# A change to a kernel

A Trainium2 kernel in raw Bass. Each change is traced through the code before it is run; then its result is given, and at the end why.

## The inputs

From the reference program:

~~~python
D_MODEL = 2048
BATCH = 1
SEQ = 256
DEPTH = 1
DEC_BATCH = 8
DEC_SEQ = 1
PAST_LEN = 2048
PAGE_SIZE = 128
S5_WIDTH = D_MODEL // 2
S5_GROUP = 16
S5_GROUPS = S5_WIDTH // S5_GROUP
S5_STATE = 64
HG_WIDTH = D_MODEL // 2
HG_HEAD_DIM = 128
HG_HEADS = HG_WIDTH // HG_HEAD_DIM
HG_CHUNK = 64
SPLIT_SIZES = (S5_WIDTH, HG_WIDTH, HG_WIDTH, HG_WIDTH, HG_WIDTH, D_MODEL, D_MODEL)
IN_COLS = sum(SPLIT_SIZES)
SPLIT_POINTS = tuple(np.cumsum(SPLIT_SIZES)[:-1].tolist())
N_GROUPS = 4
EXPERTS_PER_GROUP = 8
N_EXPERTS = N_GROUPS * EXPERTS_PER_GROUP
TOP_K = 2
D_EXPERT = 256
PLE_DIM = 256
DEEPNORM_ALPHA = (2 * DEPTH) ** 0.25
DEEPNORM_BETA = (8 * DEPTH) ** -0.25
LN_EPS = 1e-5
RMS_EPS = 1e-6
DT_MIN = 1e-3
DT_MAX = 1e-1
kernel_name = "s5_hgrn2_gated_parallel_hiermoe_decoder_step"
F32 = jnp.float32
~~~

The reference program's inputs, by name, type and shape:

~~~text
x_prompt: float32 [1, 256, 2048]
x_sample: float32 [8, 1, 2048]
p_prompt: float32 [1, 1, 256, 256]
p_sample: float32 [1, 8, 1, 256]
state_s5_re: float32 [1, 8, 64, 64]
state_s5_im: float32 [1, 8, 64, 64]
state_hgrn: float32 [1, 8, 8, 128, 128]
w_in: float32 [1, 2048, 9216]
s5_lambda_re: float32 [1, 64, 64]
s5_lambda_im: float32 [1, 64, 64]
s5_log_dt: float32 [1, 64]
s5_b_re: float32 [1, 64, 64, 16]
s5_b_im: float32 [1, 64, 64, 16]
s5_c_re: float32 [1, 64, 16, 64]
s5_c_im: float32 [1, 64, 16, 64]
s5_d: float32 [1, 1024]
s5_w_glu: float32 [1, 1024, 1024]
hg_lower_bounds: float32 [1, 1024]
hg_norm_gain: float32 [1, 128]
w_branch_a: float32 [1, 1024, 2048]
w_branch_b: float32 [1, 1024, 2048]
w_out: float32 [1, 2048, 2048]
ln1_gain: float32 [1, 2048]
ln1_bias: float32 [1, 2048]
w_group_router: float32 [1, 2048, 4]
b_group_router: float32 [1, 4]
w_expert_router: float32 [1, 2048, 32]
b_expert_router: float32 [1, 32]
w_exp_gate: float32 [1, 32, 2048, 256]
w_exp_up: float32 [1, 32, 2048, 256]
w_exp_down: float32 [1, 32, 256, 2048]
w_ple_proj: float32 [1, 256, 2048]
w_ple_gate: float32 [1, 2048, 2048]
ln2_gain: float32 [1, 2048]
ln2_bias: float32 [1, 2048]
~~~

## The kernel

This version passes the check below. Parts that the changes do not touch are left out, as marked.

~~~python
from contextlib import ExitStack
import numpy as np
import concourse.bass as bass
from concourse import mybir
F32 = mybir.dt.float32
F32R = mybir.dt.float32r
I32 = mybir.dt.int32
U32 = mybir.dt.uint32
ALU = mybir.AluOpType
ACT = mybir.ActivationFunctionType
AX_X = mybir.AxisListType.X
P = 128
D = 2048
KD = D // P
T = 256
NB = 8
NT = T + NB
# ... lines 18 to 24 left out
NEXP = GROUPS * EPG
RM = 10
FIXED = 4
# ... lines 28 to 40 stand in the diff
C_MASK = C_RS + 512
C_END = C_MASK + 8 * 128
def shape_constants():
# ... lines 44 to 62 left out
BLK_IN, BLK_GLU, BLK_BB, BLK_BA, BLK_O, BLK_END = 0, 18, 20, 24, 28, 32
N_IN, N_GLU, N_BB, N_BA, N_O, N_END = 0, 72, 76, 84, 92, 108
# ... lines 65 to 69 left out
def build(nc, t, outs):
# ... lines 71 to 73 left out
    R_XT = R_CONST + 17920
    R_Z = R_XT + KD * NT * 4
# ... lines 76 to 79 left out
    R_AR = R_HI + RH * 8192
    assert R_AR + 59520 <= end
    used_const = [R_CONST]
    def at(name, off, shape, dt=F32):
        return nc.alloc_sbuf_tensor_at(name, shape, dt, offset=off)
    def const(name, shape, dt=F32):
        size = 4
        for s in shape[1:]:
            size *= s
        off = used_const[0]
        used_const[0] = off + (size + 31) // 32 * 32
        assert used_const[0] <= R_XT, name
        return at(name, off, shape, dt)
    ident = const("ident", [P, 128])
    lowtri = const("lowtri", [P, 128])
    iota = const("iota", [P, 128])
    ones = const("ones", [P, 128])
# ... lines 97 to 117 left out
    rstd = const("rstd", [P, 3])
    nmr = const("nmr", [P, 3])
# ... lines 120 to 181 left out
    YAL = at("YAL", R_AR + 3 * ZSZ, [P, KW, NT], F32R)
    YBH = at("YBH", R_AR + 4 * ZSZ, [P, KW, NT], F32R)
    YBL = at("YBL", R_AR + 5 * ZSZ, [P, KW, NT], F32R)
# ... lines 185 to 191 stand in the diff
    ptok = at("ptok", R_AR + 52416, [P, 3, 256])
    HT = at("HT", R_XT, [P, KD, NT])
    plebuf = at("plebuf", sigtmp_at, [P, 4, NT])
    atok = at("atok", R_Z, [P, 3, D])
    hH = at("hH", R_AR + 24576, [P, 2, KD, 128], F32R)
    hL = at("hL", R_AR, [P, 2, KD, 128], F32R)
    hS = at("hS", R_AR + 52384, [P, KD, 128], F32R)
# ... lines 199 to 204 left out
    Xg = at("Xg", R_Z + 24576, [P, KD, 256])
# ... lines 206 to 212 left out
    logT = at("logT", R_Z + 40960, [36, NT])
# ... lines 214 to 240 left out
    total = at("total", o + 3584, [P, NEXP])
    choice = at("choice", o + 3712, [P, 2, 3, NEXP])
    spot = at("spot", o + 4480, [P, 2, 3, NEXP])
# ... lines 244 to 249 stand in the diff
    rank = const("rank", [P, 3, NEXP])
    flagf = const("flagf", [P, 2])
    flag = const("flag", [P, 1], I32)
    order = const("order", [P, NEXP], I32)
    with ExitStack() as ctx:
        def sem(name):
            return ctx.enter_context(nc.semaphore(name))
        bank = [ctx.enter_context(nc.psum_tensor(f"bank{n}", [P, 512], F32)) for n in range(8)]
# ... lines 258 to 260 left out
        ln_ld, p_ld, r_ld, ln2_ld = sem("ln1_loaded"), sem("p_loaded"), sem("router_loaded"), sem("ln2_loaded")
        landed = [sem(f"chunk_landed{s}") for s in range(RD)]
        m_land = [sem(f"expert_chunk_landed{n}") for n in range(RM)]
        hi_done, lo_done, chunk_used = sem("high_done"), sem("low_done"), sem("chunk_used")
        acc_ready = sem("tile_summed")
        acc_read = [sem(f"bank{m}_read") for m in range(4)]
        sig_ready = sem("sigmoid_ready")
        misc_ready = sem("side_bank_ready")
        misc_read = {b: sem(f"side_bank{b}_read") for b in (4, 5, 6, 7)}
        chain = sem("vector_chain")
        xh_done, xt_done = sem("x_high_done"), sem("x_split_done")
        a_hi, a_lo, a_raw = sem("act_high"), sem("act_low"), sem("act_raw")
        s_ones = sem("ones_set")
# ... lines 274 to 283 left out
        h_kts, h_blk, h_new = sem("hg_k_decayed"), sem("hg_v_spread"), sem("hg_state_new")
        h_stq = [sem("hg_state_in0"), sem("hg_state_in1")]
        h_sto = [sem("hg_state_out0"), sem("hg_state_out1")]
# ... lines 287 to 295 stand in the diff
        oh_ready, sel_ready, flag_ready = sem("groups_chosen"), sem("selection_ready"), sem("flag_ready")
        order_ready = sem("expert_order_ready")
        ple_sum, ple_sig = sem("ple_gate_summed"), sem("ple_sigmoid_done")
# ... lines 299 to 305 stand in the diff
        final_vectors = sem("final_vectors_there")
        f_var, f_sq, f_nmr, f_norm = (sem("final_variance"), sem("final_deviation"), sem("final_scalars"),
# ... lines 308 to 310 left out
        def chunk(n):
            def view(w, kq, cb, nk, nc_):
# ... lines 313 to 335 left out
        misc = {}
# ... lines 337 to 339 left out
        def ple_places(cb, kqs):
            for kq in kqs:
                m_at["pg", cb, kq] = len(m_size)
                m_size.append(16)
            if 3 in kqs:
                m_at["pp", cb] = len(m_size)
                m_size.append(16)
        def down_places(rnd, g):
            for h in range(2):
# ... lines 349 to 355 stand in the diff
                    for i in range(len(experts)):
                        m_at["g", rnd, g, s, i] = len(m_size)
                        m_size.append(32)
                    if rnd == 0 and g in PLE_AT:
                        ple_places(PLE_AT[g], PLE_SLICE.get(s, ()))
# ... lines 361 to 365 left out
        def gate_up_done(eng, rnd, g):
            eng.wait_ge(m_used, m_at["g", rnd, g, 3, len(PLANS[rnd][g]) - 1] + 1)
        def down_done(eng, rnd, g, h):
            eng.wait_ge(m_used, m_at["d", rnd, g, h, len(PLANS[rnd][g]) - 1] + 1)
        def group_before(rnd, g):
            return (rnd, g - 1) if g else (rnd - 1, len(PLANS[rnd - 1]) - 1)
        def by_k(x):
            return x.rearrange("p (k f) -> p k f", k=KD)
        def by_feature(x):
            return x.rearrange("p (k f) -> p f k", k=KD)
        def side_read(eng, name):
            n, b, use = misc[name]
            eng.wait_ge(misc_read[b], use)
        def summed(eng, blk, m):
# ... lines 380 to 382 left out
            for b0, n0, kqs in ((BLK_O, N_O, 4), (BLK_BA, N_BA, 2), (BLK_BB, N_BB, 2),
                                (BLK_GLU, N_GLU, 2), (BLK_IN, N_IN, 4)):
                if blk >= b0:
                    eng.wait_ge(chunk_used, n0 + kqs * (blk - b0 + 1))
# ... lines 387 to 389 left out
        def _(pe):
            ring = [4, 5, 6, 7]
            def side(name):
                b = ring[0]
                ring.append(ring.pop(0))
                uses[b] += 1
                misc[name] = (len(misc), b, uses[b])
                if uses[b] > 1:
                    pe.wait_ge(misc_read[b], uses[b] - 1)
                return bank[b]
            def stored(name):
                side_read(pe, name)
            def mm(out, w, x, start, stop):
                return nc.tensor.matmul(out, w, x, start=start, stop=stop)
# ... lines 404 to 457 left out
            def hgrn(hg, p):
# ... lines 459 to 473 left out
                if p <= 7:
# ... lines 475 to 478 left out
                    for hp in range(2):
# ... lines 480 to 482 left out
                        for q in range(4):
                            hh, c = 2 * hp + q // 2, q % 2
                            cs = slice(c * 128, (c + 1) * 128)
# ... lines 486 to 541 left out
            for c in range(N_GLU):
# ... lines 543 to 590 left out
                if c == S5_END:
# ... lines 592 to 603 left out
                    last.then_inc(misc_ready, 1)
# ... lines 605 to 614 left out
            def dense(n0, n1, blk0, kqs, xh, xl, after=None, parts=(0, 0)):
                for n in range(n0, n1):
                    kq, blk = (n - n0) % kqs, blk0 + (n - n0) // kqs
                    if n - n0 < parts[1]:
                        pe.wait_ge(a_lo, parts[0] + kq)
# ... lines 620 to 632 left out
            for k in range(2):
# ... lines 634 to 636 left out
                last.then_inc(misc_ready, 1)
            def to_tokens(name, src, ready):
                def go(j):
                    pe.wait_ge(ready, j + 1)
                    for tt, (t0, tn) in enumerate(TOK):
                        b = side((name, j, tt))
                        for q in range(4):
                            last = nc.tensor.transpose(b[0:tn, q * 128:(q + 1) * 128],
                                                       src[:, 4 * j + q, t0:t0 + tn], ident[:, :])
# ... lines 646 to 669 stand in the diff
                last.then_inc(misc_ready, 1)
            def fixed_counts():
                b = side("fixed")
                pe.wait_ge(oh_ready, 2)
                for tt, (t0, tn) in enumerate(TOK):
                    cs = slice(tt * FIXED, (tt + 1) * FIXED)
# ... lines 676 to 680 left out
                last.then_inc(misc_ready, 1)
            def counts():
                b = side("rank")
                pe.wait_ge(oh_ready, 3)
                for tt, (t0, tn) in enumerate(TOK):
                    cs = slice(tt * NEXP, (tt + 1) * NEXP)
                    for s in range(tt):
                        mm(b[0:tn, cs], ones[:, 0:tn], mem[:, s], s == 0, False)
                    mm(b[0:tn, cs], lowtri[0:tn, 0:tn], mem[0:tn, tt], tt == 0, True)
                for tt, (t0, tn) in enumerate(TOK):
                    last = mm(b[:, 3 * NEXP:4 * NEXP], ones[0:tn, :], mem[0:tn, tt], tt == 0, tt == 2)
                last.then_inc(misc_ready, 1)
            downs = [0]
            ples = [0]
# ... lines 695 to 700 stand in the diff
                c = m_at["pg", cb, kq]
# ... lines 702 to 711 stand in the diff
                    if kq == 3 and m < 3:
                        last.then_inc(ple_sum, 1)
                last.then_inc(m_used, 1)
            def ple_projection(cb):
                c = m_at["pp", cb]
                m_landed(pe, c)
                for m in range(4):
                    pe.wait_ge(ple_sig, 4 * cb + m + 1)
                    for k in range(2):
                        last = mm(bank[m][:, 0:NT], mslot[c % RM][:, k * 512 + m * 128:k * 512 + (m + 1) * 128],
                                  pT[:, k], k == 0, k == 1)
                    if m < 3:
                        last.then_inc(ple_prod, 1)
                last.then_inc(m_used, 1)
                ples[0] += 1
            def ple_tokens(cb):
                pe.wait_ge(ple_mul, 4 * cb + 4)
                for tt, (t0, tn) in enumerate(TOK):
                    b = side(("ple", cb, tt))
                    for q in range(4):
                        last = nc.tensor.transpose(b[0:tn, q * 128:(q + 1) * 128], plebuf[:, q, t0:t0 + tn],
                                                   ident[:, :])
# ... lines 734 to 745 stand in the diff
                sel = [selm[:, buf, 0, cols].bitcast(F32), selm[:, buf, 1, cols].bitcast(F32),
                       sels[0:NB, buf, cols].bitcast(F32)]
                b = side(("st", rnd, g))
                for tt, (t0, tn) in enumerate(TOK):
# ... lines 750 to 755 stand in the diff
                last.then_inc(misc_ready, 1)
            def gather(rnd, blk, u):
                b, buf = side(("ga", rnd, blk, u)), blk % 2
# ... lines 759 to 767 left out
                last.then_inc(misc_ready, 1)
            def scatter(rnd, g, nb):
# ... lines 770 to 772 left out
                for tt, (t0, tn) in enumerate(TOK):
                    b = side(("sc", rnd, g, nb, tt))
                    mm(b[0:tn, :], SelT[:, g % 2, t0:t0 + tn], outh[:, nb % 2, :], True, False)
                    mm(b[0:tn, :], SelT[:, g % 2, t0:t0 + tn], outl[:, nb % 2, :], False, True).then_inc(misc_ready, 1)
# ... lines 777 to 821 left out
            def turn(rnd, g):
# ... lines 823 to 827 left out
                last.then_inc(misc_ready, 1)
            def expert_round(rnd):
                groups = len(PLANS[rnd])
                if rnd == 0:
                    ring[:] = [5, 6, 7]
                    pe.wait_ge(split_done, 3)
# ... lines 834 to 847 stand in the diff
                            gather(rnd, nxt, 2 * s)
                            gather(rnd, nxt, 2 * s + 1)
                        if s == 2:
                            slots(rnd, g)
                        if rnd == 0 and g in PLE_AT:
                            for kq in PLE_SLICE.get(s, ()):
# ... lines 854 to 869 left out
            more = pe.value_load(flag[0:1, 0:1], min_val=0, max_val=1)
# ... lines 871 to 874 left out
        def _(sp):
# ... lines 876 to 896 left out
            for i in range(2):
                cs = slice(i * D // 2, (i + 1) * D // 2)
# ... lines 899 to 927 left out
            def ple_load(cb, kqs):
                for kq in kqs:
                    c = m_at["pg", cb, kq]
                    slot_free(c)
                    sp.dma_start(mslot[c % RM].rearrange("p (k n) -> p k n", k=4),
                                 t["w_ple_gate"][0].rearrange("(p k) n -> p k n", p=P)[
                                     :, 4 * kq:4 * kq + 4, cb * 512:(cb + 1) * 512]).then_inc(m_land[c % RM], 16)
                if 3 in kqs:
                    c = m_at["pp", cb]
                    slot_free(c)
                    sp.dma_start(mslot[c % RM][:, 0:1024].rearrange("p (k n) -> p k n", k=2),
                                 t["w_ple_proj"][0].rearrange("(k p) n -> p k n", p=P)[
                                     :, :, cb * 512:(cb + 1) * 512]).then_inc(m_land[c % RM], 16)
            def expert_round(rnd):
# ... lines 942 to 963 left out
                for g in range(len(plan)):
# ... lines 965 to 968 left out
                    for s in range(4):
                        gate_up_load(g, s)
                        if rnd == 0 and g in PLE_AT:
                            ple_load(PLE_AT[g], PLE_SLICE.get(s, ()))
                    if g:
                        down_load(g - 1)
                down_load(len(plan) - 1)
# ... lines 976 to 982 stand in the diff
            with sp.If(more > 0):
                for rnd in range(1, len(PLANS)):
                    expert_round(rnd)
            y = outs
            for tt in NORM_ORDER:
                t0, tn = TOK[tt]
                sp.wait_ge(*((f_out, tt + 1) if tt < 2 else (f_small, 1)))
                dst = y[0][0, t0:t0 + tn, :] if tt < 2 else y[1].rearrange("b a d -> (b a) d")
                sp.dma_start(dst, atok[0:tn, tt, :]).then_inc(y_out, 16)
            sp.wait_ge(y_out, 48)
        @block.gpsimd
        def _(pool):
            def state_view(x, h):
                return x[0, :, h].rearrange("b k v -> k b v")
            for k in range(KD):
                side_read(pool, ("x", k))
                nc.gpsimd.tensor_tensor(XL[:, k, :], XT[:, k, :], XH[:, k, :].bitcast(F32),
                                        ALU.subtract).then_inc(xt_done, 1)
# ... lines 1001 to 1023 left out
            for h in range(HEADS):
# ... lines 1025 to 1027 left out
                if h + 2 < HEADS:
                    pool.wait_ge(misc_ready, misc[("o", hg, hh)][0] + 1)
# ... lines 1030 to 1038 left out
            pool.dma_start(ptok[0:NB, 2, :], t["p_sample"][0].rearrange("b a c -> (b a) c")).then_inc(p_ld, 32)
            pool.wait_ge(chunk_used, N_BA)
            pool.dma_start(wrr[:, :, 0:4], t["w_group_router"][0].rearrange("(p k) g -> p k g", p=P)).then_inc(
                r_ld, 16)
            pool.dma_start(wrr[:, :, 4:36], t["w_expert_router"][0].rearrange("(p k) g -> p k g", p=P)).then_inc(
# ... lines 1044 to 1071 stand in the diff
            def side(name):
                n, b, use = misc[name]
                act.wait_ge(misc_ready, n + 1)
                return bank[b], misc_read[b]
            for k in range(KD):
                b, read = side(("x", k))
                nc.scalar.activation(XH[:, k, :], b[:, 0:NT], ACT.Copy).then_inc(xh_done, 1)
            act.wait_ge(s_par, 48)
            nc.scalar.activation(dtn[:, :], dtn[:, :], ACT.Exp).then_inc(dt_exp, 1)
            def high(n):
                s = split_count(n)
                act.wait_ge(landed[n % RD], 16 * (n // RD + 1))
                if s >= RH:
                    prev = n - RH if n - RH >= N_GLU or n < N_GLU else 4 * SPLIT_IN - RH + (n - N_GLU)
                    act.wait_ge(chunk_used, prev + 1)
                nc.scalar.activation(hi[:, s % RH, :], raw[:, n % RD, :], ACT.Copy).then_inc(hi_done, 1)
            def hgrn(hg, p):
                if p == 0:
                    for n, name in enumerate((("v", hg, 0), ("v", hg, 1), ("sv", hg), ("sk", hg))):
                        b, read = side(name)
                        if n < 2:
                            nc.scalar.activation(vtok[:, n].rearrange("p h v -> p (h v)"), b[:, :],
                                                 ACT.Copy).then_inc(read, 1)
                        else:
                            nc.scalar.activation((svtok, sktok)[n - 2][:, :], b[0:NB, :], ACT.Copy).then_inc(
                                read, 1)
                if p == 8:
                    for c in range(2):
                        b, read = side(("k", hg, c))
                        nc.scalar.activation(ktok[:, c].rearrange("p h v -> p (h v)"), b[:, :],
                                             ACT.Copy).then_inc(read, 1)
                if p == 9:
                    b, read = side(("S", hg, 0))
                    nc.scalar.activation(S0[:, :, :].rearrange("p h v -> p (h v)"), b[:, :],
                                         ACT.Copy).then_inc(read, 1)
# ... lines 1107 to 1111 left out
                if p == 14:
                    act.wait_ge(h_ms, hg + 1)
                    nc.scalar.activation(rr[:, 1, :], rr[:, 0, :], ACT.Sqrt).then_inc(h_sqrt, 1)
            high(0)
            for c in range(N_GLU):
# ... lines 1117 to 1129 left out
                if c == 5 or c == 6:
                    for ri in range(2):
                        for half in range(2):
                            b, read = side((c, ri, half))
                            dst = (BBT, CT)[c - 5][:, ri, half * 4:half * 4 + 4, :].rearrange("p k n -> p (k n)")
                            nc.scalar.activation(dst, b[:, :], ACT.Copy,
                                                 scale=-1.0 if c == 6 and ri else 1.0).then_inc(read, 1)
# ... lines 1137 to 1145 left out
                if c % 4 == 3:
                    for m in range(4):
# ... lines 1148 to 1158 left out
                        if z == 5 and j == 0:
                            act.wait_ge(chunk_used, 4 * SPLIT_IN)
                        dst = (U, Q, FG, IV, G)[z][:, j] if z < 5 else (
                            GA[:, J - 5 * KW] if J < 5 * KW + KD else GB[:, J - 5 * KW - KD])
                        nc.scalar.activation(dst, src, ACT.Copy if z in (0, 3) else ACT.Sigmoid).then_inc(
                            acc_read[m], 1)
            def bulk(xh, xraw, ready):
                act.wait_ge(*ready)
                nc.scalar.activation(xh, xraw, ACT.Copy).then_inc(a_hi, 1)
# ... lines 1168 to 1173 left out
            for n in range(N_GLU, N_END):
# ... lines 1175 to 1182 left out
                if n < N_BB and n % 2 == 1:
                    blk, b0 = (n - N_GLU) // 2, BLK_GLU
                    for m in range(4):
                        summed(act, BLK_GLU + blk, m)
                        k = 2 * KW + 4 * blk + m
                        act.wait_ge(acc_read[(m + 2) % 4], b0 + blk + (m >= 2))
                        nc.scalar.activation(sigtmp[:, k % 2, :], bank[m][:, 0:NT], ACT.Sigmoid).then_inc(
                            sig_ready, 1)
                if n == N_O:
                    for k in range(2):
                        b, read = side(f"p{k}")
                        nc.scalar.activation(pT[:, k, :], b[:, 0:NT], ACT.Copy).then_inc(read, 1)
                def to_htok(j):
                    for tt, (t0, tn) in enumerate(TOK):
                        b, read = side(("h", j, tt))
                        act.wait_ge(stat_done, 3 * j + tt + 1)
                        nc.scalar.activation(by_feature(htok[0:tn, tt, :])[:, 32 * j:32 * j + 32, :],
                                             b[0:tn, :].rearrange("p (f k) -> p f k", k=KD),
# ... lines 1201 to 1227 stand in the diff
            nc.scalar.activation(rsm[:, :, 1], rsm[:, :, 0], ACT.Exp).then_inc(r_exp2, 1)
            def ple_sigmoid(cb):
                if cb:
                    act.wait_ge(misc_ready, misc["ple", cb - 1, 2][0] + 1)
                for m in range(4):
                    if m < 3:
                        act.wait_ge(ple_sum, 3 * cb + m + 1)
# ... lines 1235 to 1241 stand in the diff
                b, read = side(("cg", rnd, g))
                ne = len(PLANS[rnd][g])
                width = 128 // ne
                for i in range(ne):
                    rows = slice(width * i, width * (i + 1))
                    last = nc.scalar.activation(combg[rows, g % 2:g % 2 + 1], b[rows, i:i + 1], ACT.Copy)
# ... lines 1248 to 1255 stand in the diff
                        down_done(act, rnd, g, nb // 2)
                    if nb >= 2:
                        act.wait_ge(misc_ready, misc["sc", rnd, g, nb - 2, 2][0] + 1)
                    elif first_group[rnd] + g:
                        act.wait_ge(misc_ready, misc[("sc", *group_before(rnd, g), nb + 2, 2)][0] + 1)
                    else:
                        act.wait_ge(sel_ready, 2)
                    nc.scalar.activation(outh[:, nb % 2, :], bank[nb][:, :], ACT.Copy).then_inc(out_high, 1)
            def silu(rnd, g):
                gate_up_done(act, rnd, g)
                nc.scalar.activation(gsil[:, :], bank[4][:, 0:FE], ACT.Silu).then_inc(silu_done, 1)
            def turn(rnd, g):
                b, read = side(("hid", rnd, g))
                nc.scalar.activation(hidT[:, :, :].rearrange("p j s -> p (j s)"), b[:, 0:256], ACT.Copy).then_inc(
# ... lines 1270 to 1294 left out
            more = act.value_load(flag[0:1, 0:1], min_val=0, max_val=1)
# ... lines 1296 to 1298 left out
            for i, tt in enumerate(NORM_ORDER):
# ... lines 1300 to 1303 left out
                nc.scalar.activation(atok[0:tn, tt, :], atok[0:tn, tt, :], ACT.Identity,
                                     bias=nmr[0:tn, tt:tt + 1], scale=rstd[0:tn, tt:tt + 1]).then_inc(f_norm, 1)
        @block.vector
        def _(dve):
# ... lines 1308 to 1315 left out
            def side(name):
                n, b, use = misc[name]
                dve.wait_ge(misc_ready, n + 1)
                return bank[b], misc_read[b]
# ... lines 1320 to 1495 left out
            def level(hg, i):
# ... lines 1497 to 1502 left out
                def half(x, u):
# ... lines 1504 to 1872 left out
            for n in range(N_GLU, N_END):
# ... lines 1874 to 1887 left out
                if n < N_BB and n % 2 == 1:
                    blk = (n - N_GLU) // 2
                    for m in range(4):
# ... lines 1891 to 1894 left out
                        last.then_inc(acc_read[m], 1)
                    dve.wait_ge(acc_read[3], BLK_GLU + blk + 1)
                    v.memset(told, 0.0).then_inc(a_raw, 1)
                if N_BB <= n < N_BA and n % 2 == 1:
                    for m in range(4):
                        J = 4 * ((n - N_BB) // 2) + m
                        summed(dve, BLK_BB + J // 4, m)
                        v.tensor_tensor(GB[:, J, :], bank[m][:, 0:NT], GB[:, J, :], ALU.mult).then_inc(
                            acc_read[m], 1)
                if N_BA <= n < N_O and n % 2 == 1:
                    blk = (n - N_BA) // 2
                    for m in range(4):
                        J = 4 * blk + m
                        summed(dve, BLK_BA + blk, m)
                        v.tensor_tensor(GA[:, J, :], bank[m][:, 0:NT], GA[:, J, :], ALU.mult).then_inc(
                            acc_read[m], 1)
                    js = slice(4 * blk, 4 * blk + 4)
                    for m in range(4):
                        dve.wait_ge(acc_read[m], BLK_BA + blk + 1)
# ... lines 1914 to 1916 left out
                if N_O <= n and (n - N_O) % 4 == 3:
                    for m in range(4):
                        J = n - N_O - 3 + m
                        summed(dve, BLK_O + J // 4, m)
                        v.scalar_tensor_tensor(out=XT[:, J, :], in0=XT[:, J, :], scalar=ALPHA,
                                               in1=bank[m][:, 0:NT], op0=ALU.mult, op1=ALU.add).then_inc(
                            acc_read[m], 1)
                    for m in range(4):
                        dve.wait_ge(acc_read[m], BLK_O + (n - N_O) // 4 + 1)
                    v.memset(told, 0.0).then_inc(hpre, 1)
                if n == N_END - 1:
# ... lines 1928 to 1932 left out
                    for tt, (t0, tn) in enumerate(TOK):
                        deviations(tt, tn)
                    settle()
                    v.memset(told, 0.0).then_inc(ln_var, 1)
                    dve.wait_ge(ln_sq, 1)
                    link(v.reciprocal(rstd[:, :], rstd[:, :]))
# ... lines 1939 to 1973 stand in the diff
            def ple_product(cb):
                for m in range(4):
                    if m < 3:
                        dve.wait_ge(ple_prod, 3 * cb + m + 1)
                    else:
                        dve.wait_ge(m_used, m_at["pp", cb] + 1)
                    v.tensor_tensor(plebuf[:, m, :], bank[m][:, 0:NT], plebuf[:, m, :], ALU.mult).then_inc(
                        ple_mul, 1)
            def ple_add(cb):
                for tt, (t0, tn) in enumerate(TOK):
                    b, read = side(("ple", cb, tt))
                    cs = slice(cb * 512, (cb + 1) * 512)
# ... lines 1986 to 1994 stand in the diff
                    cs = slice(nb * 512, (nb + 1) * 512)
                    v.tensor_tensor(atok[0:tn, tt, cs], atok[0:tn, tt, cs], b[0:tn, :], ALU.add).then_inc(read, 1)
                if nb == 3:
                    for tt in range(3):
                        side_read(dve, ("sc", rnd, g, nb, tt))
            def store(rnd, g, nb):
# ... lines 2001 to 2015 stand in the diff
                v.scalar_tensor_tensor(out=hid[:, :], in0=bank[4][:, FE:2 * FE], scalar=combg[:, g % 2:g % 2 + 1],
                                       in1=gsil[:, :], op0=ALU.mult, op1=ALU.mult).then_inc(hid_done, 1)
            def expert_round(rnd):
                groups = len(PLANS[rnd])
                if rnd:
                    for tt, (t0, tn) in enumerate(TOK):
                        for cs, taken in ((slice(0, WIDE), 64), (slice(WIDE, NEXP), 64 if rnd > 1 else 32)):
                            link(v.tensor_scalar(rank[0:tn, tt, cs], rank[0:tn, tt, cs], -float(taken), None,
                                                 ALU.add))
                    settle()
                    dve.wait_ge(misc_ready, misc["cg", rnd - 1, len(PLANS[rnd - 1]) - 1][0] + 1)
                    select(rnd, 0)
# ... lines 2028 to 2034 stand in the diff
                    if rnd == 0 and g in PLE_AT:
                        ple_product(PLE_AT[g])
# ... lines 2037 to 2042 stand in the diff
            with dve.If(more > 0):
                for rnd in range(1, len(PLANS)):
                    expert_round(rnd)
                dve.wait_ge(ln2_ld, 32 * len(PLANS))
# ... lines 2047 to 2051 left out
            def final_statistics(i):
# ... lines 2053 to 2059 left out
                v.tensor_scalar(rstd[0:tn, tt:tt + 1], mv[0:tn, tt, 1:2], LN_EPS, None, ALU.add).then_inc(f_var, 1)
            def final_scalars(i):
# ... lines 2062 to 2064 left out
                final_link(v.reciprocal(rstd[0:tn, tt:tt + 1], rstd[0:tn, tt:tt + 1]))
                dve.wait_ge(tail, done[0])
                v.scalar_tensor_tensor(out=nmr[0:tn, tt:tt + 1], in0=mv[0:tn, tt, 0:1], scalar=-1.0,
                                       in1=rstd[0:tn, tt:tt + 1], op0=ALU.mult, op1=ALU.mult).then_inc(f_nmr, 1)
            def final_gain_bias(i):
# ... lines 2070 to 2076 stand in the diff
            final_statistics(0)
            final_scalars(0)
# ... lines 2079 to 2104 left out
~~~

## The check

Each version is built for the chip and then run in the instruction-level simulator with its race detector on. The run must end, and the outputs must be finite and agree with the reference within bounds. A version can fail by a data race, a semaphore race, a deadlock, NaN or inf, wrong values, a read of memory that it has not written, or a refusal by the build. The simulator fills memory that was never written with NaN and refuses most reads of bytes that still belong to an earlier tile.

## Change 1, to the kernel above

~~~diff
--- before.py
+++ after.py
@@ -28,13 +28,17 @@
 WIDE = 8
 PAIRS = [[2 * g, 2 * g + 1] for g in range(NEXP // 2)]
 QUADS = [[WIDE + 4 * g + i for i in range(4)] for g in range((NEXP - WIDE) // 4)]
-PLANS = [PAIRS[:WIDE // 2] + QUADS] + [PAIRS] * 4
-PLE_AT = {5: 1, 6: 2, 7: 3}
+PLANS = [PAIRS[:2] + QUADS[:2] + PAIRS[2:4] + QUADS[2:]] + [PAIRS] * 4
+PLE_AT = {2: 0, 3: 1, 6: 2, 7: 3}
+REST_AT = 8
 PLE_SLICE = {1: (0,), 2: (1,), 3: (2, 3)}
 ALPHA = 2.0 ** 0.25
 LN_EPS, RMS_EPS = 1e-5, 1e-6
 TOK = [(0, 128), (128, 128), (256, 8)]
 NORM_ORDER = (2, 0, 1)
+NORM_ACT = ((0, 0), (0, 1), (2, 1))
+NORM_DVE = ((2, 0), (1, 0), (1, 1))
+HT_ACT = (9, 11, 13, 15)
 LEVELS = [1, 2, 4, 8, 16, 32, 64]
 C_ID, C_LT, C_IO, C_MJ, C_MC, C_MB, C_CS = 0, 128, 256, 384, 388, 390, 392
 C_RS = 408
@@ -185,7 +189,6 @@
     MH = at("MH", R_Z + ZSZ, [P, KD, NT], F32R)
     ML = at("ML", R_Z + 3 * ZSZ, [P, KD, NT], F32R)
     htok = at("htok", R_AR, [P, 3, D])
-    ln1 = at("ln1", R_AR + 24576, [P, 2, D])
     wrr = at("wrr", R_AR + 40960, [P, KD, 36])
     rbias = at("rbias", R_AR + 47104, [P, 36])
     pT = at("pT", R_AR + 50272, [P, 2, NT])
@@ -244,6 +247,8 @@
     spotid = at("spotid", o + 5248, [P, 2, 3])
     memn = at("memn", o + 5312, [P, 3, NEXP])
     over = at("over", o + 5696, [P, 4])
+    ln1 = const("ln1", [P, 2, KD])
+    warm = const("warm", [P, 1])
     oh = const("oh", [P, 3, GROUPS])
     mem = const("mem", [P, 3, NEXP])
     comb = const("comb", [P, 3, NEXP])
@@ -287,9 +292,10 @@
         h_ms, h_sqrt, h_rstd = sem("hg_ms"), sem("hg_sqrt"), sem("hg_rstd")
         h_fin, h_done = sem("hg_final"), sem("hg_done")
         hpre, stat_done = sem("h_pre_ready"), sem("stats_taken")
-        ln_var, ln_sq, ln_nmr, ln_norm = sem("variance"), sem("deviation"), sem("ln_scalars"), sem("normalized")
+        ln_var, ln_sq, ln_nmr = sem("variance"), sem("deviation"), sem("ln_scalars")
         gained, small_gain = sem("gained"), sem("small_tile_gain")
-        h_ready, h_small = sem("h_ready"), sem("h_small_tile_ready")
+        norm_act, norm_dve = sem("normalized_by_scalar"), sem("normalized_by_vector")
+        logT_done, logT_read = sem("logits_summed"), sem("logits_copied")
         r_exp, r_exp2 = sem("group_exp"), sem("expert_exp")
         gm_neg, e_diff = sem("group_max"), sem("expert_diff")
         comb_ready = sem("weights_ready")
@@ -299,7 +305,6 @@
         ple_prod, ple_mul = sem("ple_projected"), sem("ple_multiplied")
         zeroed, split_done = sem("small_selection_zeroed"), sem("h_split_done")
         h_high = sem("h_tokens_high")
-        base_done = sem("residual_scaled")
         m_used = sem("expert_chunk_used")
         silu_done, hid_done, hidT_done = sem("silu_done"), sem("hidden_done"), sem("hidden_transposed")
         out_high, out_low = sem("expert_out_high"), sem("expert_out_low")
@@ -349,7 +354,6 @@
                 for i in range(len(PLANS[rnd][g])):
                     m_at["d", rnd, g, h, i] = len(m_size)
                     m_size.append(16)
-        ple_places(0, range(4))
         for rnd, plan in enumerate(PLANS):
             for g, experts in enumerate(plan):
                 for s in range(4):
@@ -646,24 +650,32 @@
                         last.then_inc(misc_ready, 1)
                 return go
             dense(N_O, N_END, BLK_O, 4, MH, ML, to_tokens("h", XT, hpre), parts=(6, 4))
-            for k in range(KD):
+            def h_features(k):
                 b = side(("ht", k))
+                if k % 8 == 0:
+                    pe.wait_ge(norm_act, 1 + k // 4)
+                    pe.wait_ge(norm_dve, 2 + k // 8)
                 for tt, (t0, tn) in enumerate(TOK):
-                    if k == 0:
-                        pe.wait_ge(*((h_ready, tt + 1) if tt < 2 else (h_small, 1)))
                     last = nc.tensor.transpose(b[:, t0:t0 + tn], htok[0:tn, tt, k * 128:(k + 1) * 128],
                                                ident[0:tn, 0:tn])
                 last.then_inc(misc_ready, 1)
-            b = side("logT")
-            pe.wait_ge(r_ld, 64)
-            for k in range(KD - 4, KD):
+            def logits(k):
+                if k == 0:
+                    pe.wait_ge(r_ld, 64)
+                    pe.wait_ge(acc_read[3], BLK_END)
                 stored(("ht", k))
+                last = mm(bank[3][0:36, 0:NT], wrr[:, k], HT[:, k], k == 0, k == KD - 1)
+                if k == KD - 1:
+                    last.then_inc(logT_done, 1)
             for k in range(KD):
-                last = mm(b[0:36, 0:NT], wrr[:, k], HT[:, k], k == 0, k == KD - 1)
-            last.then_inc(misc_ready, 1)
+                h_features(k)
+                if k >= 2:
+                    logits(k - 2)
+            logits(KD - 2)
+            logits(KD - 1)
             def logits_by_token():
                 b = side("log")
-                stored("logT")
+                pe.wait_ge(logT_read, 1)
                 for tt, (t0, tn) in enumerate(TOK):
                     last = nc.tensor.transpose(b[0:tn, tt * 36:(tt + 1) * 36], logT[:, t0:t0 + tn],
                                                ident[0:36, 0:36])
@@ -695,6 +707,8 @@
             def banks_free(m):
                 if downs[0]:
                     pe.wait_ge(out_low, 4 * downs[0] - 3 + m)
+                else:
+                    pe.wait_ge(acc_read[m], BLK_END)
                 if ples[0]:
                     pe.wait_ge(ple_mul, 4 * ples[0] - 3 + m)
             def ple_gate(cb, kq):
@@ -702,10 +716,7 @@
                 m_landed(pe, c)
                 for m in range(4):
                     if kq == 0:
-                        if cb:
-                            banks_free(m)
-                        else:
-                            pe.wait_ge(acc_read[m], BLK_END)
+                        banks_free(m)
                     for k in range(4):
                         last = mm(bank[m][:, 0:NT], mslot[c % RM][:, k * 512 + m * 128:k * 512 + (m + 1) * 128],
                                   HT[:, 4 * kq + k], kq == 0 and k == 0, kq == 3 and k == 3)
@@ -734,12 +745,15 @@
                     last.then_inc(misc_ready, 1)
             stored("p0")
             stored("p1")
-            ple_gate(0, 0)
             logits_by_token()
-            for kq in range(1, 4):
-                ple_gate(0, kq)
             fixed_counts()
-            ple_projection(0)
+            def rest(j):
+                for tt, (t0, tn) in enumerate(TOK):
+                    b = side(("rest", j, tt))
+                    for q in range(4):
+                        last = nc.tensor.transpose(b[0:tn, q * 128:(q + 1) * 128], HT[:, 4 * j + q, t0:t0 + tn],
+                                                   ident[:, :])
+                    last.then_inc(misc_ready, 1)
             def slots(rnd, g):
                 ne = len(PLANS[rnd][g])
                 cols, buf = slice(g % 2 * 128, (g % 2 + 1) * 128), g // 2 % 2
@@ -750,6 +764,7 @@
                     last = nc.tensor.transpose(b[:, t0:t0 + tn], sel[tt], ident[0:tn, 0:tn])
                 last.then_inc(misc_ready, 1)
                 b = side(("cg", rnd, g))
+                pe.wait_ge(comb_ready, 1)
                 for tt, (t0, tn) in enumerate(TOK):
                     e0 = PLANS[rnd][g][0]
                     last = mm(b[:, 0:ne], sel[tt], comb[0:tn, tt, e0:e0 + ne], tt == 0, tt == 2)
@@ -834,14 +849,14 @@
                     pe.wait_ge(zeroed, 3)
                 for u in range(8):
                     gather(rnd, 0, u)
-                if rnd == 0:
-                    ple_tokens(0)
                 for g in range(groups):
                     nxt = g // 2 + 1
                     def between(s):
                         if g >= 2 and s < 2:
                             scatter(rnd, g - 2, 2 * s)
                             scatter(rnd, g - 2, 2 * s + 1)
+                        if (rnd, g) == (0, REST_AT):
+                            rest(s)
                         if (rnd, g, s) == (0, 0, 1):
                             counts()
                         if g % 2 and 2 * nxt < groups:
@@ -976,7 +991,6 @@
                 gate_up_done(sp, rnd, len(plan) - 1)
                 for i, n in enumerate(("ln2_gain", "ln2_bias")):
                     sp.dma_start(ln2[:, i, :], t[n].to_broadcast([P, D])).then_inc(ln2_ld, 16)
-            ple_load(0, range(4))
             expert_round(0)
             sp.wait_ge(flag_ready, 1)
             more = sp.value_load(flag[0:1, 0:1], min_val=0, max_val=1)
@@ -1044,28 +1058,22 @@
                 r_ld, 16)
             pool.dma_start(rbias[:, 0:4], t["b_group_router"].to_broadcast([P, 4])).then_inc(r_ld, 16)
             pool.dma_start(rbias[:, 4:36], t["b_expert_router"].to_broadcast([P, 32])).then_inc(r_ld, 16)
-            pool.wait_ge(chunk_used, N_O)
             for i, n in enumerate(("ln1_gain", "ln1_bias")):
-                pool.dma_start(ln1[:, i, :], t[n].to_broadcast([P, D])).then_inc(ln_ld, 16)
-            pool.wait_ge(ln_ld, 32)
-            pool.wait_ge(ln_norm, 1)
-            small_h, small_y = htok[0:NB, 2, :], atok[0:NB, 2, :]
-            nc.gpsimd.tensor_tensor(by_k(small_h), by_k(small_h), ln1[0:NB, 0, :].rearrange(
-                "p (f k) -> p k f", k=KD), ALU.mult).then_inc(small_gain, 1)
-            pool.wait_ge(small_gain, 1)
-            nc.gpsimd.tensor_tensor(by_k(small_h), by_k(small_h), ln1[0:NB, 1, :].rearrange(
-                "p (f k) -> p k f", k=KD), ALU.add).then_inc(h_small, 1)
+                pool.dma_start(ln1[:, i, :], t[n][0].rearrange("(p k) -> p k", p=P)).then_inc(ln_ld, 16)
+            small_y = atok[0:NB, 2, :]
             pool.wait_ge(chunk_used, N_END)
             nc.gpsimd.memset(hS[:, :, :].bitcast(F32), 0.0).then_inc(zeroed, 1)
             for buf in range(2):
                 nc.gpsimd.memset(sels[:, buf, :].bitcast(F32), 0.0).then_inc(zeroed, 1)
+            for tt in range(3):
+                nc.gpsimd.memset(atok[:, tt, :], 0.0).then_inc(zeroed, 1)
             pool.wait_ge(st_out, 16 * 6)
             for i in range(2):
                 pool.wait_ge(h_sto[i], 16 * 4)
             pool.wait_ge(final_vectors, 1)
             pool.wait_ge(f_norm, 1)
             nc.gpsimd.tensor_tensor(small_y, small_y, ln2[0:NB, 0, :], ALU.mult).then_inc(small_gain, 1)
-            pool.wait_ge(small_gain, 2)
+            pool.wait_ge(small_gain, 1)
             nc.gpsimd.tensor_tensor(small_y, small_y, ln2[0:NB, 1, :], ALU.add).then_inc(f_small, 1)
         @block.scalar
         def _(act):
@@ -1201,27 +1209,33 @@
                                              ACT.Copy).then_inc(read, 1)
                 if N_O + 4 < n < N_END and (n - N_O) % 4 == 1:
                     to_htok((n - N_O) // 4 - 1)
+                if n == N_O:
+                    act.wait_ge(s_ones, 1)
+                    nc.scalar.activation(warm[:, :], ones[:, 0:1], ACT.Sqrt)
                 if n == N_END - 1:
                     to_htok(3)
                     act.wait_ge(ln_var, 1)
                     nc.scalar.activation(rstd[:, :], rstd[:, :], ACT.Sqrt).then_inc(ln_sq, 1)
                     act.wait_ge(ln_nmr, 1)
-                    for tt in NORM_ORDER:
+                    for tt, half in NORM_ACT:
                         tn = TOK[tt][1]
-                        nc.scalar.activation(htok[0:tn, tt, :], htok[0:tn, tt, :], ACT.Identity,
-                                             bias=nmr[0:tn, tt:tt + 1], scale=rstd[0:tn, tt:tt + 1]).then_inc(
-                            ln_norm, 1)
-            for k in range(0, KD, 2):
-                b, read = side(("ht", k))
-                nc.scalar.activation(HT[:, k, :], b[:, 0:NT], ACT.Copy).then_inc(read, 1)
-            b, read = side("logT")
-            nc.scalar.activation(logT[:, :], b[0:36, 0:NT], ACT.Copy).then_inc(read, 1)
-            act.wait_ge(h_ready, 2)
-            act.wait_ge(h_small, 1)
+                        x = htok[0:tn, tt, 1024 * half:1024 * (half + 1)]
+                        nc.scalar.activation(x, x, ACT.Identity, bias=nmr[0:tn, tt:tt + 1],
+                                             scale=rstd[0:tn, tt:tt + 1]).then_inc(norm_act, 1)
+            act.wait_ge(norm_dve, 1)
+            act.wait_ge(norm_act, 3)
             act.wait_ge(zeroed, 1)
             nc.scalar.activation(hS[0:NB], by_k(htok[0:NB, 2, :]), ACT.Copy).then_inc(h_high, 1)
+            act.wait_ge(norm_dve, 3)
             for tt in range(2):
                 nc.scalar.activation(hH[:, tt], by_k(htok[:, tt, :]), ACT.Copy).then_inc(h_high, 1)
+            act.wait_ge(ln_ld, 32)
+            for k in HT_ACT:
+                b, read = side(("ht", k))
+                nc.scalar.activation(HT[:, k, :], b[:, 0:NT], ACT.Identity, bias=ln1[:, 1, k:k + 1],
+                                     scale=ln1[:, 0, k:k + 1]).then_inc(read, 1)
+            act.wait_ge(logT_done, 1)
+            nc.scalar.activation(logT[:, :], bank[3][0:36, 0:NT], ACT.Copy).then_inc(logT_read, 1)
             act.wait_ge(gm_neg, 1)
             nc.scalar.activation(gex[:, :, :], gex[:, :, :], ACT.Exp).then_inc(r_exp, 1)
             act.wait_ge(e_diff, 1)
@@ -1235,7 +1249,6 @@
                     else:
                         act.wait_ge(m_used, m_at["pg", cb, 3] + 1)
                     nc.scalar.activation(plebuf[:, m, :], bank[m][:, 0:NT], ACT.Sigmoid).then_inc(ple_sig, 1)
-            ple_sigmoid(0)
             def slots(rnd, g):
                 b, read = side(("st", rnd, g))
                 nc.scalar.activation(SelT[:, g % 2, :], b[:, 0:NT], ACT.Copy).then_inc(read, 1)
@@ -1248,8 +1261,11 @@
                 last.then_inc(read, 1)
             def gather(rnd, blk, u):
                 b, read = side(("ga", rnd, blk, u))
-                nc.scalar.activation(Xg[:, 2 * u:2 * u + 2, :].rearrange("p k s -> p (k s)"),
-                                     b[:, :], ACT.Copy).then_inc(read, 1)
+                for k in range(2 * u, 2 * u + 2):
+                    cs = slice(k % 2 * 256, k % 2 * 256 + 256)
+                    last = nc.scalar.activation(Xg[:, k, :], b[:, cs], ACT.Identity, bias=ln1[:, 1, k:k + 1],
+                                                scale=ln1[:, 0, k:k + 1])
+                last.then_inc(read, 1)
             def store(rnd, g):
                 for nb in range(4):
                     if nb % 2 == 0:
@@ -1939,35 +1955,37 @@
                     settle()
                     v.scalar_tensor_tensor(out=nmr[:, :], in0=mv[:, :, 0], scalar=-1.0, in1=rstd[:, :],
                                            op0=ALU.mult, op1=ALU.mult).then_inc(ln_nmr, 1)
-                    dve.wait_ge(ln_ld, 32)
-                    for i, tt in enumerate(NORM_ORDER):
-                        if tt < 2:
-                            dve.wait_ge(ln_norm, i + 1)
-                            v.tensor_tensor(by_k(htok[:, tt, :]), by_k(htok[:, tt, :]), ln1[:, 0, :].rearrange(
-                                "p (f k) -> p k f", k=KD), ALU.mult).then_inc(gained, 1)
-                            dve.wait_ge(gained, tt + 1)
-                            v.tensor_tensor(by_k(htok[:, tt, :]), by_k(htok[:, tt, :]), ln1[:, 1, :].rearrange(
-                                "p (f k) -> p k f", k=KD), ALU.add).then_inc(h_ready, 1)
-            for k in range(1, KD, 2):
-                b, read = side(("ht", k))
-                v.tensor_copy(HT[:, k, :], b[:, 0:NT]).then_inc(read, 1)
-            for tt in range(3):
-                tn = TOK[tt][1]
-                if tt == 2:
-                    dve.wait_ge(h_small, 1)
-                v.tensor_scalar(atok[0:tn, tt, :].rearrange("p (f k) -> p f k", k=KD),
-                                by_feature(htok[0:tn, tt, :]), ALPHA, None, ALU.mult).then_inc(base_done, 1)
-            dve.wait_ge(h_high, 1)
-            v.tensor_tensor(hS[32:32 + NB], by_k(htok[0:NB, 2, :]), hS[0:NB].bitcast(F32),
-                            ALU.subtract).then_inc(split_done, 1)
-            dve.wait_ge(split_done, 1)
-            dve.wait_ge(base_done, 3)
+                    dve.wait_ge(ln_nmr, 1)
+                    for tt, half in NORM_DVE:
+                        tn = TOK[tt][1]
+                        x = htok[0:tn, tt, 1024 * half:1024 * (half + 1)]
+                        v.tensor_scalar(x, x, rstd[0:tn, tt:tt + 1], nmr[0:tn, tt:tt + 1], ALU.mult,
+                                        ALU.add).then_inc(norm_dve, 1)
+            def h_low(tt, half):
+                ks = slice(8 * half, 8 * half + 8)
+                dve.wait_ge(h_high, tt + 2)
+                dve.wait_ge(misc_ready, misc["ht", 8 * half + 7][0] + 1)
+                v.tensor_tensor(hL[:, tt, ks], by_k(htok[:, tt, :])[:, ks], hH[:, tt, ks].bitcast(F32),
+                                ALU.subtract).then_inc(split_done, 1)
+            dve.wait_ge(ln_ld, 32)
+            for k in range(KD):
+                if k not in HT_ACT:
+                    b, read = side(("ht", k))
+                    v.tensor_scalar(HT[:, k, :], b[:, 0:NT], ln1[:, 0, k:k + 1], ln1[:, 1, k:k + 1], ALU.mult,
+                                    ALU.add).then_inc(read, 1)
+                if k == 5:
+                    dve.wait_ge(h_high, 1)
+                    v.tensor_tensor(hS[32:32 + NB], by_k(htok[0:NB, 2, :]), hS[0:NB].bitcast(F32),
+                                    ALU.subtract).then_inc(split_done, 1)
+                if k == 8:
+                    h_low(0, 0)
+                if k == 10:
+                    h_low(1, 0)
+            h_low(0, 1)
+            h_low(1, 1)
+            dve.wait_ge(split_done, 5)
             groups_of_tokens()
             experts_of_tokens()
-            for tt in range(2):
-                dve.wait_ge(h_high, tt + 2)
-                v.tensor_tensor(hL[:, tt], by_k(htok[:, tt, :]), hH[:, tt].bitcast(F32),
-                                ALU.subtract).then_inc(split_done, 1)
             fixed_ranks()
             order_of_experts()
             weights_of_tokens()
@@ -1986,9 +2004,16 @@
                     v.tensor_tensor(atok[0:tn, tt, cs], atok[0:tn, tt, cs], b[0:tn, :], ALU.add).then_inc(read, 1)
                 for tt in range(3):
                     side_read(dve, ("ple", cb, tt))
-            ple_product(0)
-            ple_add(0)
             ranks()
+            def rest(j):
+                for tt, (t0, tn) in enumerate(TOK):
+                    b, read = side(("rest", j, tt))
+                    x = atok[0:tn, tt, :].rearrange("p (f k) -> p k f", k=KD)[:, 4 * j:4 * j + 4, :]
+                    v.scalar_tensor_tensor(out=x, in0=b[0:tn, :].rearrange("p (k f) -> p k f", k=4), scalar=ALPHA,
+                                           in1=x, op0=ALU.mult, op1=ALU.add).then_inc(read, 1)
+                if j == 3:
+                    for tt in range(3):
+                        side_read(dve, ("rest", j, tt))
             def scatter(rnd, g, nb):
                 for tt, (t0, tn) in enumerate(TOK):
                     b, read = side(("sc", rnd, g, nb, tt))
@@ -2001,15 +2026,20 @@
                 dve.wait_ge(out_high, 4 * (first_group[rnd] + g) + nb + 1)
                 v.tensor_tensor(outl[:, nb % 2, :], bank[nb][:, :], outh[:, nb % 2, :].bitcast(F32),
                                 ALU.subtract).then_inc(out_low, 1)
-            def give_back(rnd, g):
+            def give_back(rnd, g, more=False):
                 store(rnd, g, 0)
                 store(rnd, g, 1)
                 scatter(rnd, g, 0)
                 store(rnd, g, 2)
                 scatter(rnd, g, 1)
+                if more:
+                    rest(0)
                 store(rnd, g, 3)
                 scatter(rnd, g, 2)
                 scatter(rnd, g, 3)
+                if more:
+                    for j in range(1, 4):
+                        rest(j)
             def hidden(rnd, g):
                 dve.wait_ge(silu_done, first_group[rnd] + g + 1)
                 side_read(dve, ("cg", rnd, g))
@@ -2028,7 +2058,7 @@
                     select(rnd, 1)
                 for g in range(groups):
                     if g >= 2:
-                        give_back(rnd, g - 2)
+                        give_back(rnd, g - 2, (rnd, g) == (0, REST_AT))
                     hidden(rnd, g)
                     if g % 2 and 2 * (g // 2 + 2) < groups:
                         select(rnd, g // 2 + 2)
@@ -2037,6 +2067,7 @@
                         ple_add(PLE_AT[g])
                 give_back(rnd, groups - 2)
                 give_back(rnd, groups - 1)
+            dve.wait_ge(zeroed, 6)
             expert_round(0)
             dve.wait_ge(flag_ready, 1)
             more = dve.value_load(flag[0:1, 0:1], min_val=0, max_val=1)
@@ -2070,7 +2101,7 @@
                 tt = NORM_ORDER[i]
                 dve.wait_ge(f_norm, i + 1)
                 v.tensor_tensor(atok[:, tt, :], atok[:, tt, :], ln2[:, 0, :], ALU.mult).then_inc(gained, 1)
-                dve.wait_ge(gained, 2 + i)
+                dve.wait_ge(gained, i)
                 v.tensor_tensor(atok[:, tt, :], atok[:, tt, :], ln2[:, 1, :], ALU.add).then_inc(f_out, 1)
             dve.wait_ge(ln2_ld, 32)
             v.memset(told, 0.0).then_inc(final_vectors, 1)
~~~

### Trace

1. The hunks in order.
 - Constants: PLANS interleaves PAIRS and QUADS. PLE_AT gains group 2 for cb 0. REST_AT=8, NORM_ACT, NORM_DVE and HT_ACT are new.
 - `ln1` moves from R_AR+24576 [P,2,D] to a const [P,2,KD]; `warm` [P,1] is new.
 - Semaphores: norm_act, norm_dve, logT_done and logT_read come in; ln_norm, h_ready, h_small and base_done go.
 - `ple_places(0, range(4))` before the rounds goes.
 - PE: h_features and logits interleave, logits go to bank 3, banks_free gains an else, `rest` is new, cg waits comb_ready, ple_tokens(0) goes.
 - SP: the up-front ple_load(0) goes.
 - Pool: ln1 loads by partition, small-tile gain and bias go, three atok memsets come.
 - ACT: Sqrt warm, half normalizations, HT for four k, logT from bank 3, gather with gain and bias.
 - DVE: half normalizations, HT for twelve k, h_low, rest, `zeroed` 6, `gained` counts.

2. Constant space. `ln1` is 2*16*4 = 128 bytes and `warm` pads to 32, so 160 bytes are added to a region bounded by R_XT - R_CONST = 17920, asserted in `const`. The full sum lies in omitted lines. The region cannot be summed here; growth is small.

3. Feature layout. The old code used `ln1[...].rearrange("p (f k) -> p k f")` against by_k(htok), so feature index is f*16+k, and htok column k*128+f. HT[:, k] then has partition f, feature f*16+k. The new load, `t[n][0].rearrange("(p k) -> p k", p=P)`, puts feature p*16+k at ln1[p, i, k]. HT gain `ln1[:,0,k:k+1]` matches. `t[n].to_broadcast([P, D])` suggests t[n] is [1, D]; p_sample-style indexing `[0]` on others agrees. The gather output Xg[:, k, :] has partitions f too, so the same gain applies.

4. Unselected slots in gather. A slot with no token gathers 0, now Xg = bias instead of 0. Its combg is 0 because comb times an empty sel column is 0, and scatter uses SelT, zero there. The values stay finite and vanish. A selected token appears once in its column, so the bias adds once.

5. Normalization halves. ACT does (0,0),(0,1),(2,1); DVE does (2,0),(1,0),(1,1). PE at k=0 waits norm_act>=1 and norm_dve>=2: halves (0,0), (2,0), (1,0). At k=8: norm_act >= 1+2=3, norm_dve >= 3. Columns 0-1023 are k 0..7, so halves match. ACT's first activation needs ln_nmr 1; ACT wrote rstd itself by Sqrt, and DVE replaced it by nothing after. The reciprocal is before ln_sq? The code shows `dve.wait_ge(ln_sq, 1)` then the reciprocal linked, then settle, then nmr; ln_nmr thus follows rstd. DVE waits ln_nmr itself before reading nmr.

6. Is there a hole where htok is written by to_htok before DVE normalizes? DVE waits ln_sq, which ACT's Sqrt raises after to_htok(3), and ln_nmr follows. Closed.

7. hS and hH. ACT waits norm_dve 1 and norm_act 3 for tile 2: (2,0) and (2,1). hS[0:NB] needs zeroed>=1. Then norm_dve>=3 for tile 1. hH at R_AR+24576 is 2*16*128*4 = 16384 bytes, ending at 40960; the old ln1 lay there. wrr starts at 40960. hL sits at R_AR, 16384 bytes, which overlaps htok [P,3,D]: tiles 0 and 1 occupy bytes 0-16383 exactly. hL[:, tt, k] overwrites htok[:, tt, k*128..] in place. So hL writes must follow every reader of those columns: PE transposes of that k, ACT's hH copy.

8. h_low(tt, half): waits h_high >= tt+2 and misc_ready past ("ht", 8*half+7). misc_ready is PE in-order, so all ht 0..7 transposes are complete. At k==8 in the DVE loop, h_low(0,0) waits for PE to issue ht 7. PE's ht k waits for its bank's reader from ring use before. Ring is [4,5,6,7], so ht 7 needs ht 3's read, already done by DVE. In place subtract: input and output same address, same order; exact same element, fine. In h_low the previous hS use at k==5: hS[32:40] reads htok tile 2 (bytes 16384-24575), not overlapped by hL.

9. Could the DVE and ACT ht loops deadlock? ACT does h_high copies before HT 9, and those wait norm_dve 3 and zeroed 1. `zeroed` comes from pool after chunk_used N_END, independent. DVE at k=5 waits h_high 1; at k=8 h_high 2; both precede ACT's HT wait. DVE k=10 waits h_high 3 — also before HT 9. PE: ht 13 needs ht 9 read by ACT; ACT reads after the copies. h_low(0,1) after the loop waits ht 15, which needs ht 11 by ACT; ACT waits only on misc. No cycle.

10. Logits. `logits(k-2)` waits stored(("ht", k-2)). bank[3] use: waits acc_read[3]>=BLK_END, the last dense read. bank 3 is outside the ring. First matmul start=True at k=0, accumulates to 15 while transposes go to other banks: no zero region clash. The next bank 3 writer: ple_gate(0,0) or the down projections of round 0. ACT copies logT and increments logT_read; PE waits logT_read 1 in logits_by_token, which precedes round 0. Closed. logT at R_Z+40960: its overlap with MH/ML (R_Z+ZSZ, ZSZ = KW*NT*4 = 8448; ML spans 25344 to 42240) matters, but dense matmuls finished before (ln_var depends on the hpre sums). HT at R_XT overlaps XT: writers wait ht transposes, after every XT transpose. Closed.

11. `act.wait_ge(ln_ld, 32)`: two DMAs of 16 each, full total, so sound. No intermediate waits. The new loads come on pool after rbias. r_ld waits 64 as before. A column of [P,KD] contiguous 64 bytes; legal.

12. atok memsets. atok at R_Z [P,3,D] is 24576 bytes, R_Z to R_Z+24576. Occupants there: U,Q..., MH at R_Z+8448. Pool waits chunk_used N_END, meaning every dense matmul has consumed MH and ML. Old writers of atok on DVE also came after dense. Other tenants of R_Z: Xg begins at R_Z+24576, outside. Does something still read R_Z..+24576, such as state DMAs or DVE bulk merges? Reads by DVE of GA, GB precede the last dense o matmuls, and GA, GB lie outside atok's bytes. Pool waits `st_out` for the state outputs only after the memsets, but those tensors' places are in omitted lines; in the old code DVE wrote atok in the same window with no such wait printed. The routing scratch sits at `o`, whose base is omitted; memsets touch only atok's bytes.
 DVE scratch for routing (`total`, `choice`, `spotid`) at o: whether it overlaps atok is unseen, yet atok was already live (base scaling) before routing in the old code, as `base_done` 3 was awaited before groups_of_tokens. Closed by that order.

13. plebuf at sigtmp_at, ptok, unaffected. `dve.wait_ge(zeroed, 6)`: 1+2+3 = 6, the total. PE waits zeroed 3 before gathers: hS and both sels are the first three in Pool program order. A single engine's increments; Pool cores complete each instruction before signalling, though the page warns only about reads across cores. In-order increments hold. ACT's `zeroed, 1` likewise is hS.

14. Is anything on DVE writing sels before zeroed? select(0,·) sits after waits at the omitted lines; unchanged, though it now might lack a predecessor. The removed wait `h_small` there did not cover sels. expert_round(0) now waits zeroed 6 before, and earlier select calls are in unprinted lines, which kept their own guards.

15. split_done: DVE counts hS 1, then four h_low halves, total 5. PE printed `pe.wait_ge(split_done, 3)`, not changed by the diff, in expert_round for rnd 0. Question: does 3 cover both tiles' both halves? Order of increments: hS (1), h_low(0,0) (2), h_low(1,0) (3), h_low(0,1) (4), h_low(1,1) (5). So 3 leaves hL[:, :, 8:16] unordered by this wait. Gather u reads features 2u, 2u+1; u from 4 on reads hL's second half. Other waits on PE before: logits_by_token waits logT_read, from ACT only. Then fixed_counts waits oh_ready >= 2. oh_ready is incremented by groups_of_tokens or experts_of_tokens or later on DVE, which come after `dve.wait_ge(split_done, 5)`. PE's fixed_counts therefore runs after split 5. Also counts. Closed: oh_ready>=2 follows DVE's wait for 5, provided oh_ready is DVE's in those functions; groups chosen is named for that.

16. PE banks. Order round 0 on the ring [5,6,7]: bank 4 becomes gate/up accumulators. Last users of bank 4: side banks with rest of logs; the switch waits are in omitted lines. The removed side uses (logT, ple 0) shift the rotation. Sides used after h: ht 16, log 1, fixed 1, versus before ht 16, logT 1, log 1, fixed 1 (ple_tokens came in the round). Rotation before dropping bank 4 needs bank 4's reader complete before gate matmuls start. Before: 19 sides, after: 18. Previously the up-front p0,p1, h sides: h uses 12. The list `ring[:]` is reset, so order is fresh; each side call waits its own bank's previous use. For bank 4, no side wait occurs; a gate matmul into bank 4 needs ordering after bank 4's last read. Ring position: sides to date before ht: unknown modulo 4. ht k is read by DVE or ACT, all stored by logits(15). log is read by DVE, and fixed by DVE. If bank 4 holds "log" or "fixed", the gate needs gathers, which need sel_ready from DVE select, after fixed_ranks. Closed through DVE order.

17. cg waits comb_ready 1 before reading comb. comb_ready was presumably increments in weights_of_tokens, DVE, before ranks. Closed: DVE does not wait on cg before weights_of_tokens.

18. PE/DVE order in round 0. m_at follows ple_places inside the round for PLE_AT groups at slices 1..3; SP's ple_load follows the same condition. For cb 0 at group 2: banks_free waits out_low, since downs>0 if down(0) ran before group 2. PE's rest: group 8, between(s): scatter(6, 2s), (2s+1) for s<2, then rest(s). So PE order: s0: sc0, sc1, rest0; s1: sc2, sc3, rest1; s2: rest2; s3: rest3. DVE give_back(6, more): store 0,1, sc0, store2, sc1, rest0, store3, sc2, sc3, rest1,2,3. They match. groups = 4+6 = 10, so REST_AT 8 exists and hidden(8) follows.
 - rest interleaves with gather/slots calls on the ring of three: g=8 is even, so no gathers; slots at s==2 comes after rest(2), read by ACT. misc names need counting, handled by `misc`.
 - DVE rest 3 comes before hidden(8), which needs PE to finish gate-up; PE's slots then waits on rest reads and comb_ready 1. No cycle.

19. PLE on group 2, 3 with give_back. Group 2: between has scatter(0), ple gates; PE ple_projection waits ple_sig, needs ACT. Same scheme as groups 6, 7; for group 3 odd, gather also occurs, as 5 and 7 did before. ple_sigmoid for cb>0 waits misc ("ple", cb-1, 2). For cb 0 no wait: plebuf reuses sigtmp, last read by DVE in the GLU, far earlier. Closed.

20. combg slots width is 128//ne; ne now alternates 2,2,4,4,2,2,4,4,4,4. Selection pairs groups 2b, 2b+1: block 0 both pairs, block 1 both quads, block 2 pairs, block 3 quads, block 4 quads. Previously 2,2,2,2,4... so blocks were homogeneous as well. Does `select` index order ranges from PLANS or from fixed position? `cs, taken in ((slice(0, WIDE), 64), ...)` covers experts 0..7 as pairs and 8..31 as quads; the plan keeps the same experts, reordered. The body of select is unprinted; e0 in PE is PLANS[rnd][g][0], generic. SP loads and select's width may rely on `g < WIDE//2`; unseen, so no guess.

21. `gained`: previously DVE incremented gained twice in LN1 (tiles 0,1), and final waited 2+i. Now final i runs for i=1,2, so waits 1 and 2; tt tile 2 (i=0) is Pool's. small_gain 2 to 1 likewise. Consistent.

22. f_norm, final ACT unchanged. ACT `warm` reads ones after s_ones; `warm` has no reader. The final value: atok starts at 0, sums, and rest adds ALPHA*h to each tile: ALPHA*x + in1. rest layout: b[tok, q*128+f] viewed (k f), atok viewed (f k): feature f*16+4j+q. Correct. HT stays alive to group 8: at R_XT; other tenants of R_XT are in omitted lines, but HT was previously live to group 7's ple_gate. The only extension is to group 8. ln2's load waits gate_up_done of the last group, group 9, after PE has issued rest in group 8, so even an overlay on HT would be ordered.

23. Weighing. Every printed wait matches its total; the nearest danger is `split_done, 3` on PE against five increments, closed by fixed_counts' oh_ready wait behind DVE's wait for 5. The riskiest new access is hL written over htok in halves, closed by misc_ready of ht 7 and ht 15 plus h_high. A pass is the forecast, with the remaining doubt in unprinted select and load bodies.

Verdict before the run: it passes the check (chance of passing: 74 in 100).

### Result

The version passed the check. It also gave the right result on a Trainium2 chip.

## Why change 1 passed

A near version failed with a data race:

~~~text
RaceCondition: Single-core race (core 0)
READ(comb_192) without proper synchronization with prior op WRITE(comb_192) which is DVE instruction #1245, but this READ is only synchronized with DVE instructions through #1237.
Prior Instruction I-30541 : DVE TensorTensor wait:S[vector_chain]>=829 out=[dt.float32@comb_192_set:[[96, 128], [1, 96]]] in=[dt.float32@spot_184_set:[[192, 128], [1, 96]], dt.float32@spot_184_set+96:[[192, 128], [1, 96]]] op=AluOpType.add  update:S[weights_ready]++1
[cut]
~~~

From that version to this one:

~~~diff
--- before.py
+++ after.py
@@ -765,4 +765,5 @@
                 last.then_inc(misc_ready, 1)
                 b = side(("cg", rnd, g))
+                pe.wait_ge(comb_ready, 1)
                 for tt, (t0, tn) in enumerate(TOK):
                     e0 = PLANS[rnd][g][0]
@@ -2101,5 +2102,5 @@
                 dve.wait_ge(f_norm, i + 1)
                 v.tensor_tensor(atok[:, tt, :], atok[:, tt, :], ln2[:, 0, :], ALU.mult).then_inc(gained, 1)
-                dve.wait_ge(gained, 2 + i)
+                dve.wait_ge(gained, i)
                 v.tensor_tensor(atok[:, tt, :], atok[:, tt, :], ln2[:, 1, :], ALU.add).then_inc(f_out, 1)
             dve.wait_ge(ln2_ld, 32)
~~~

The tightest place is the first read of `comb` on PE. In `slots`, `last = mm(b[:, 0:ne], sel[tt], comb[0:tn, tt, e0:e0 + ne], tt == 0, tt == 2)` reads what DVE writes in `weights_of_tokens()`.

In the kernel before the change, that order came indirectly. After the gathers of round 0, PE ran `ple_tokens(0)`, which waits `ple_mul` 4. DVE raised `ple_mul` in `ple_product(0)`, which it issued after `weights_of_tokens()`. The change moves that PLE block to group 2, so the cover is gone before `slots(0, 0)`. The line `pe.wait_ge(comb_ready, 1)` replaces it.

The near version lacks that line. Its message names the write `comb_192`, DVE instruction #1245, a TensorTensor whose update is `weights_ready` plus 1, and `comb_ready` is `sem("weights_ready")`. The read was ordered only through #1237. The cut message does not show the reading instruction; it is likely the `cg` matmul. PE issues in order, so one wait at value 1 covers the later groups.

The deciding rule comes from the Trainium skill's overview page and the message: engines run independently, and a cross-engine read needs a semaphore wait that reaches the write.

The trace in hindsight. The forecast was right. Step 17 decided the near version's point: it saw the wait before `comb` is read and that DVE needs no `cg` result first. It rested on "presumably" for the increment, which the message now shows on #1245, and it did not say that `ple_tokens(0)` had been the cover. Step 23 called the `hL` overlay the riskiest access instead.

Step 5 is false in "DVE replaced it by nothing after": `link(v.reciprocal(rstd[:, :], rstd[:, :]))` rewrites `rstd`; the same step then says so.

Steps 2, 12, 14, 15, 16, 18, 19 and 20 leaned on left-out lines, for the const space, the scratch at `o`, `sels`, `oh_ready`, `sel_ready`, the `downs` count, the place of `ple_tokens` in the round and the body of `select`. The pass settles these doubts for this input in the simulator, and the chip run gave the right result.

To carry over. When a block of work is moved later, list the waits it contained and check whether any of them was the only thing ordering a later read on the same engine, here PE's read of `comb` behind DVE's write.
